# A change to a kernel

A Trainium2 kernel in raw Bass. Each change is traced through the code before it is run; then its result is given, and at the end why.

## The inputs

From the reference program:

~~~python
D_MODEL = 1024
BATCH = 1
SEQ = 512
DEPTH = 2
CTX_LEN = 256
GRID_W = 64
D_MIX = D_MODEL
D_CONV = D_MIX // 2
CONV_WIDTH = 31
H_MLSTM = 4
D_MLSTM = D_MIX - D_CONV
HD_MLSTM = D_MLSTM // H_MLSTM
MLSTM_CHUNK = 64
N_GATES = 4
EVEN_IN = 2 * D_CONV + 4 * D_MLSTM + N_GATES * H_MLSTM
D_POOL = D_MIX // 4
POOL_WINDOWS = (2, 4, 8, 16)
POOL_GROUP = D_POOL // len(POOL_WINDOWS)
HEAD_DIM = 128
N_Q_HEADS = (D_MIX - D_POOL) // HEAD_DIM
N_KV_HEADS = 2
Q_PER_KV = N_Q_HEADS // N_KV_HEADS
D_Q = N_Q_HEADS * HEAD_DIM
D_KV = N_KV_HEADS * HEAD_DIM
ODD_IN = D_POOL + D_Q + 2 * D_KV
Q_BLOCK = 128
ROPE_THETA = 10000.0
D_FF = 256 * ((8 * D_MODEL // 3 + 255) // 256)
FFN_CONV_WIDTH = 3
N_EVEN = (DEPTH + 1) // 2
N_ODD = DEPTH // 2
EPS = 1e-6
ADA_STD = 0.5
kernel_name = 'hybrid_conv_mlstm_pool_gqa_dit_block'
~~~

The reference program's inputs, by name, type and shape:

~~~text
x: float32 [1, 512, 1024]
c: float32 [1, 1024]
ctx: float32 [1, 256, 1024]
c_ctx: float32 [1024]
ada_w: float32 [2, 1024, 6144]
ada_b: float32 [2, 6144]
mix_pre_g: float32 [2, 1024]
mix_post_g: float32 [2, 1024]
ffn_pre_g: float32 [2, 1024]
ffn_post_g: float32 [2, 1024]
ffn_w_in: float32 [2, 1024, 5632]
ffn_conv_w: float32 [2, 3, 2816]
ffn_w_out: float32 [2, 2816, 1024]
even_w_in: float32 [1, 1024, 3088]
even_w_out: float32 [1, 1024, 1024]
conv_dw_w: float32 [1, 31, 512]
conv_ln_g: float32 [1, 512]
conv_ln_b: float32 [1, 512]
mlstm_gate_b: float32 [1, 4, 4]
mlstm_norm_g: float32 [1, 512]
odd_w_in: float32 [1, 1024, 1536]
odd_w_out: float32 [1, 1024, 1024]
pool_w: float32 [1, 4, 64, 64]
pool_scale: float32 [1, 256]
q_norm_g: float32 [1, 128]
k_norm_g: float32 [1, 128]
~~~

## The kernel

This version passes the check below. Parts that the changes do not touch are left out, as marked.

~~~python
from collections import namedtuple
from contextlib import ExitStack
import numpy as np
import concourse.bass as bass
from concourse import mybir
F32 = mybir.dt.float32
F32R = mybir.dt.float32r
ALU = mybir.AluOpType
ACT = mybir.ActivationFunctionType
AX = mybir.AxisListType
P = 128
D = 1024
KD = D // P
LAT = 512
CTX = 256
T = LAT + CTX
NT = T // P
NL = LAT // P
EPS = 1e-6
D_FF = 2816
FT = D_FF // P
TAPS = 31
HEADS = 4
HD = 128
GATE_COL = 3072
VW = HD + 1
N_VECTORS = 19
N_Q, N_KV = 6, 2
WINDOWS = (2, 4, 8, 16)
FFN_GROUPS = (8, 8, 6)
SEGS = {T: ((0, LAT), (LAT, T)), LAT: ((0, LAT),)}
HALF = TAPS // 2
U_LAT, U_CTX = HALF, 2 * HALF + LAT
# ... lines 34 to 41 left out
class Steps:
    def __init__(self, eng, sem):
        self.eng, self.sem, self.count, self.reg, self.per, self.first = eng, sem, 0, None, 0, 0
    def done(self, ins):
        self.count += 1
        ins.then_inc(self.sem, 1)
        return self.value()
    def value(self):
        return self.count if self.reg is None else self.reg * self.per + self.count
    def wait(self, value=None):
        self.eng.wait_ge(self.sem, self.value() if value is None else value)
# ... lines 53 to 57 left out
        self.reg = None
# ... lines 59 to 66 stand in the diff
        for g, size in enumerate(FFN_GROUPS):
            order += [(f"up{l}{g}", size, 2), (f"down{l}{g}", 1, size)]
# ... lines 69 to 76 left out
    for name, nt, ktiles in (("out0", NT, KD), ("down00", NT, 8), ("down01", NT, 8), ("down02", NT, 6),
                             ("out1", NL, KD), ("down10", NL, 8), ("down11", NL, 8), ("down12", NL, 6)):
# ... lines 79 to 86 left out
EDGES = ("out0", "down02", "out1", "down12")
# ... lines 88 to 95 left out
BESIDE = {"out0": (2, 0, 8), "down00": (10, 0, 10)}
# ... lines 97 to 111 left out
TOUCHES = [[(q, d, t) for q in range(NT) for _, (d, t0, t1) in STEPS[q] for t in range(t0 // P, t1 // P)
# ... lines 113 to 122 stand in the diff
    ctx = ExitStack()
    with ctx:
        used = {}
        def sem(name):
            if name not in used:
                used[name] = ctx.enter_context(nc.semaphore(name))
            return used[name]
# ... lines 130 to 132 left out
        def place(name, shape, dt=F32, offset=None):
            size = int(np.prod(shape[1:])) * (2 if dt == mybir.dt.bfloat16 else 4)
            if offset is None:
                offset = at[0]
                at[0] += (size + 31) // 32 * 32
                assert at[0] <= top, (name, at[0] - top)
            assert offset + size <= top, name
            return nc.alloc_sbuf_tensor_at(name, shape, dt, offset=offset)
        x = place("x", [P, NT, D])
        H0 = at[0]
        h_hi = place("h_hi", [P, KD, T], F32R)
        h_lo = place("h_lo", [P, KD, T], F32R)
# ... lines 145 to 150 left out
        ident = place("ident", [P, P])
        ones = place("ones", [P, P])
# ... lines 153 to 157 left out
        cond = place("cond", [P, KD, 2])
        small = place("small", [P, 72])
        st, yroot, xroot = (small[:, 12 * q:12 * q + 12].rearrange("p (q j) -> p q j", q=2) for q in range(3))
        ysq = small[:, 36:48].rearrange("p (j q) -> p j q", q=2)
        xsq, eps, gate_b, mark = small[:, 48:54], small[:, 54:55], small[:, 55:57], small[:, 57:69]
        ADA = at[0]
        ada_w = place("ada_w", [P, 4, 2, 512])
        ada_acc = place("ada_acc", [P, 512])
        A0 = at[0]
        ARENA = top // 32 * 32 - A0
        assert ARENA >= 83960, ARENA
        qkov = place("qkov", [P, 16, T], offset=A0)
        negM = place("negM", [P, 2, 2, T], offset=A0 + 8 * T * 4)
        sig_b = place("sig_b", [P, 4, T], offset=A0 + 8 * T * 4)
        v_tok = place("v_tok", [P, NT, HEADS, VW], offset=A0 + 49152)
# ... lines 173 to 187 stand in the diff
        hid_hi = place("hid_hi", [P, 8, T], F32R, offset=A0)
        hid_lo = place("hid_lo", [P, 8, T], F32R, offset=A0 + 24576)
# ... lines 190 to 227 left out
        acc = ctx.enter_context(nc.psum_tensor("acc", [P, 2, 2, 2 * 512], F32))
        m_dram = nc.dram_tensor("m_rows", (2, HEADS, T), F32, kind="Internal").ap()
# ... lines 230 to 235 left out
        unit_done = sem("unit_done")
        set_free = [sem("set0_free"), sem("set1_free")]
        ada_full = [sem(f"ada_full{q}") for q in range(4)]
        ada_used, ada_out = sem("ada_used"), sem("ada_out")
# ... lines 240 to 246 stand in the diff
        turned, t_ready, t_other, t_high, h_tile = (sem(n) for n in ("turned", "t_ready", "t_other", "t_high", "h_tile"))
        xt_full, xt_taken, cols_used, cols_taken = (sem(n) for n in ("xt_full", "xt_taken", "cols_used", "cols_taken"))
        gates_set, gates_out, gates_in = sem("gates_set"), sem("gates_out"), sem("gates_in")
        def psum_free(eng, u, i=0):
            eng.wait_ge(set_free[u % 2], u // 2 + 1 + i)
        def psum_full(eng, u, i=0):
            eng.wait_ge(unit_done, u + 1 + 2 * i)
        def psum_read(eng, u, i=0):
            eng.wait_ge(set_free[u % 2], u // 2 + 2 + i)
        def loaded(n, i=0):
            return 16 * (n // 2 + 1) + 32 * i
        w_even = a["even_w_in"][0].rearrange("(k p) n -> p k n", p=P)
# ... lines 259 to 262 left out
        w_ffn_out = [a["ffn_w_out"][l].rearrange("(k p) n -> p k n", p=P) for l in range(2)]
# ... lines 264 to 269 stand in the diff
            if not a:
                return (four + [bank(far, 0, 1), bank(far, 1, 1)])[j]
# ... lines 272 to 301 left out
        def load(sp, n, src, i=0):
# ... lines 303 to 305 left out
        def load_unit(sp, n, w, col, i=0):
            for part in range(2):
                load(sp, n + part, w[:, 4 * part:4 * part + 4, bass.ds(col, 256)], i)
# ... lines 309 to 314 left out
        def load_ada(sp, seq, l, cols, i=0, per=0):
# ... lines 316 to 320 left out
        def _(sp):
# ... lines 322 to 348 left out
            for part in range(2):
                n = G["gate"] + part
                sp.wait_ge(low, n + 3)
                for q, (dst, src) in enumerate(((0, 4), (4, 12), (32, 0), (36, 8))):
                    if q == 3:
                        sp.wait_ge(sem("gate_parts"), 48 * (part + 1))
# ... lines 355 to 362 stand in the diff
                for e in range(first, end):
                    for half in range(2):
                        if e:
                            sp.wait_ge(adam_used, 2 * (e - 1) + half + 1)
                        else:
# ... lines 368 to 385 stand in the diff
                                 allow_slow_non_contiguous=True).then_inc(gates_out, 16)
            def gates_everywhere(row, dst, streams):
                for s in range(streams):
                    sp.dma_start(dst[:, s, :], g_dram[row + s].partition_broadcast(P)).then_inc(gates_in, 16)
            def load_beside(name, w, first, order):
                seq, l, cols = BESIDE[name]
# ... lines 392 to 502 left out
        def product(pe, u, n, rhs, ready, segs=SEGS[T], i=0, ada=None, of=None, halves=(0, 1), amid=None):
            s = u % 2
            psum_free(pe, u, i)
            for part in range(2):
                slot = (n + part) % 4
                pe.wait_ge(low, n + part + 5 + 4 * i)
                for kk in range(4):
                    k = 4 * part + kk
                    ready(k)
                    for m in halves:
                        c = slice(m * P, (m + 1) * P)
                        for q, (w, x_) in enumerate(((w_hi, rhs[0]), (w_hi, rhs[1]), (w_lo, rhs[0]))):
                            for t0, t1 in segs:
                                last = nc.tensor.matmul(acc[:, s, m, t0:t1], w[:, slot, kk, c], x_[:, k, t0:t1],
                                                        start=(k == 0 and q == 0), stop=(k == KD - 1 and q == 2))
                if amid and not part:
                    amid()
            if ada:
                last = ada_columns(pe, u, i, ada, of or sums_of)
            last.then_inc(unit_done, 1)
# ... lines 523 to 605 left out
        def _(pe):
            def always(k):
                pass
            def transpose(dst, src, rows_=P):
                return nc.tensor.transpose(dst, src, ident[0:rows_, 0:rows_])
# ... lines 611 to 652 left out
            for j in range(4):
# ... lines 654 to 703 stand in the diff
                    pe.wait_ge(sem("p_ready"), 16 * hd + e + 1)
                    for t in range(t0 // P, t1 // P):
                        b, c = divmod(6 * d + t, 3)
                        dst = acc[:, 0, b // 2, (b % 2) * 512 + c * VW:(b % 2) * 512 + (c + 1) * VW]
                        last = nc.tensor.matmul(dst, probs[e % 4][:, t * P - t0:t * P - t0 + P], v_tok[:, ORDER[q], hd, :],
                                                start=(q, d, t) == FIRST_TOUCH[b], stop=(q, d, t) == LAST_TOUCH[b],
# ... lines 710 to 716 stand in the diff
                for kk in range(4):
                    last = nc.tensor.matmul(acc[:, 0, 1, c:c + 2], ada_m[:, half, kk, x_ * P:(x_ + 1) * P], cond[:, 4 * half + kk, :],
                                            start=False, stop=(half == 1 and kk == 3), skip_group_check=True)
# ... lines 720 to 726 stand in the diff
                    pending = None
                if z >= 2:
# ... lines 729 to 744 stand in the diff
                        last = transpose(acc[:, 1, z % 2, j * P:(j + 1) * P], h_tok[:, j, :])
                if z < len(ITEMS) - 1:
                    last.then_inc(sem("slot_full"), 1)
                else:
                    last.then_inc(unit_done, 2)
                if pending:
                    if pending[1] == 0 and hd:
# ... lines 752 to 759 stand in the diff
                segs, nt = SEGS[tokens], tokens // P
                for g, off, count, chunks in SEGMENTS[l]:
# ... lines 762 to 773 left out
                    if off + count == FFN_GROUPS[g] // 2:
# ... lines 775 to 781 stand in the diff
# ... lines 782 to 863 left out
            for n in range(N_Q * NL):
# ... lines 865 to 871 left out
                if n + 2 < N_Q * NL:
# ... lines 873 to 879 stand in the diff
                                            pT[:, n % 2, j * P:(j + 1) * P], start=(j == 0), stop=(j == NT - 1))
# ... lines 881 to 887 stand in the diff
            sa = Steps(act, sem("act_step"))
# ... lines 889 to 894 left out
            def unit_high(n, i=0):
                take_high(n, i)
                take_high(n + 1, i)
            def take_ada(l, u, c, i=0):
                bias = (vec0, vec1)[l]
                nv = len(c.vectors)
                for q in range(4):
                    t = 4 * c.cols + q + 4 * c.per_cols * i
                    at_ = 1008 + nv * q
                    dst = mods_flat[:, l, bass.ds(t, 1), :] if nv == 2 else mods_flat[:, l, bass.ds(t, 1), c.vectors[0]]
# ... lines 905 to 913 stand in the diff
                nc.scalar.activation(dst, x[:, j, :], ACT.Square, scale=1.0 / 32, accum_out=xsq[:, j:j + 1]
                                     ).then_inc(sem("x_square"), 1)
                act.wait_ge(sem("x_square"), q + 1)
                nc.scalar.activation(xroot[:, 0, j:j + 1], xsq[:, j:j + 1], ACT.Sqrt, bias=eps[:, 0:1]).then_inc(x_root, 1)
            def tile_half(name, j, l, comp):
                q = TOK[name].chain + j
                s_ = stream(j)
# ... lines 921 to 1063 left out
            nc.scalar.activation(rows[0:8, 0, :], acc[0:8, u % 2, 0, 0:T], ACT.Identity, bias=gate_b[0:8, 0:1]
                                 ).then_inc(set_free[u % 2], 1)
# ... lines 1066 to 1068 left out
            sa.wait()
# ... lines 1070 to 1123 stand in the diff
                    last = nc.scalar.activation(sq_junk[:, j, :], h_tok[:, j, :], ACT.Square, accum_out=hss[:, 0, j:j + 1])
                last.then_inc(sem("hss_ready"), 1)
                act.wait_ge(sem("hss_recip"), hd + 1)
                nc.scalar.activation(hss[:, 1, :], hss[:, 1, :], ACT.Sqrt).then_inc(sem("hss_root"), 1)
            def head_out(hd):
# ... lines 1129 to 1142 stand in the diff
                        if 16 * hd + e == 3:
                            act.wait_ge(sem("conv_done"), 1)
                        if 16 * hd + e >= 4:
                            act.wait_ge(sem("p_used"), 16 * hd + e - 3)
                        nc.scalar.activation(probs[e % 4][:, 0:t1 - t0], negM[:, hd % 2, d, t0:t1], ACT.Exp,
# ... lines 1148 to 1155 stand in the diff
                                             ACT.Abs).then_inc(sem("den_abs"), 1)
# ... lines 1157 to 1219 left out
            nc.scalar.activation(kT[:, :, :], acc[:, u % 2, :, 0:T], ACT.Copy).then_inc(set_free[u % 2], 1)
# ... lines 1221 to 1227 stand in the diff
            nc.scalar.activation(v1[:, 0:4, :], acc[:, u % 2, 0, :].rearrange("p (j c) -> p j c", c=256), ACT.Copy)
            nc.scalar.activation(v1[:, 4:6, :], acc[:, u % 2, 1, 0:512].rearrange("p (j c) -> p j c", c=256), ACT.Copy
                                 ).then_inc(set_free[u % 2], 1)
            act.wait_ge(sem("pool_taken"), 1)
            def pool_high():
                nc.scalar.activation(h_hi[:, 0:2, 0:LAT], ps2[:, :, 0:LAT], ACT.Copy).then_inc(sem("pool_high"), 1)
# ... lines 1234 to 1257 left out
        def _(dve):
            sd = Steps(dve, sem("dve_step"))
            mods_flat = mods[:, :, :, :, :].rearrange("p l c k s -> p l (c k) s")
            def vt(out_, in0, in1, op):
                return nc.vector.tensor_tensor(out_, in0, in1, op)
            def ada_sums(c, of, i=0):
# ... lines 1264 to 1266 left out
                for k in range(KD):
                    if k % 2 == 0:
                        dve.wait_ge(ada_full[k // 2], 16 * (seq + 1) + 16 * c.per_seq * i)
                    for e, x_ in enumerate(c.vectors):
# ... lines 1271 to 1273 left out
                        else:
# ... lines 1275 to 1278 left out
                            ins = nc.vector.scalar_tensor_tensor(of[e], w, scale, of[e], ALU.mult, ALU.add)
# ... lines 1280 to 1287 left out
            def unit_low(n, i=0):
                take_low(n, i)
                take_low(n + 1, i)
# ... lines 1291 to 1295 left out
            def gain_gate(l, comp, col, streams=2):
# ... lines 1297 to 1305 stand in the diff
                sd.wait()
                nc.vector.tensor_scalar(xn[j % 2][:, :], x[:, j, :], xroot[:, 1, j:j + 1], None, ALU.mult).then_inc(xn_ready, 1)
            def tile_half(name, j, l, comp):
                q = TOK[name].chain + j
                s_ = stream(j)
                dve.wait_ge(turned, q + 1)
# ... lines 1312 to 1486 left out
            def conv_tile(t, lows):
                dve.wait_ge(sem("sig_used"), t // 2 + 1)
                dst = conv_u[:, t, HALF:HALF + taps_len]
                for w in range(TAPS):
# ... lines 1491 to 1495 left out
                    else:
                        ins = nc.vector.scalar_tensor_tensor(dst, src, tap, dst, ALU.mult, ALU.add)
# ... lines 1498 to 1530 left out
            sd.wait()
            nc.vector.tensor_scalar(r8[1], r8[1], -1.0, None, ALU.mult)
            nc.vector.tensor_scalar(r8[2], r8[2], -1.0, None, ALU.mult).then_inc(sem("rows_ready"), 1)
# ... lines 1534 to 1559 stand in the diff
                if z < len(ITEMS) - 1:
                    dve.wait_ge(sem("slot_full"), z + 1)
                else:
# ... lines 1563 to 1574 stand in the diff
                    s_tile = ORDER[q]
# ... lines 1576 to 1579 left out
                        dve.wait_ge(sem("e_ready"), e + 1)
# ... lines 1581 to 1586 stand in the diff
                        sd.done(vt(den[:, 1].rearrange("p b c -> p (b c)")[:, 6 * d:6 * d + 6],
                                   den[:, 0].rearrange("p b c -> p (b c)")[:, 6 * d:6 * d + 6],
                                   gcols[:, 2 + d, :, hd + 4 * d], ALU.max))
                    sd.wait()
# ... lines 1591 to 1744 left out
            head_means(4, bank(other, 1, 1), slice(NL * N_Q, 36))
# ... lines 1746 to 1752 stand in the diff
                   acol[:, c:c + NT].unsqueeze(2).to_broadcast([P, NT, P]), ALU.mult).then_inc(
# ... lines 1754 to 1761 left out
            def head_low(hd):
                dve.wait_ge(sem("o_high"), hd + 1)
                c = (hd % 2) * 512
                vt(h_lo[:, 2 + hd, 0:LAT], acc[:, 1, 1, c:c + 512], h_hi[:, 2 + hd, 0:LAT].bitcast(F32), ALU.subtract
                   ).then_inc(h_ready, 1)
            for n in range(N_Q * NL + 1):
# ... lines 1768 to 1783 left out
                if n < N_Q * NL:
                    dve.wait_ge(sem("score_exp"), n + 1)
                    sd.done(nc.vector.reciprocal(arow[:, n, 3:4], arow[:, n, 2:3]))
                    sd.wait()
                    nc.vector.tensor_scalar(ptile[:, n % 2, :], ptile[:, n % 2, :], arow[:, n, 3:4], None, ALU.mult
                                            ).then_inc(sem("pn_ready"), 1)
# ... lines 1790 to 1796 stand in the diff
# ... lines 1797 to 1799 left out
        def _(pool):
            nc.gpsimd.memset(mark[:, 9:10], 0.0).then_inc(low, 4)
            nc.gpsimd.memset(mark[:, 10:11], 0.0).then_inc(ada_used, 4)
            for k in range(KD):
                pool.wait_ge(t_high, k + 1)
# ... lines 1805 to 1822 stand in the diff
                        if t0 <= s_tile * P < t1:
                            pool.wait_ge(sem("e_ready"), 16 * hd + e + 1)
                            block_ = probs[e % 4][:, s_tile * P - t0:s_tile * P - t0 + P]
# ... lines 1826 to 1836 stand in the diff
# ... lines 1837 to 1874 left out
~~~

## The check

Each version is built for the chip and then run in the instruction-level simulator with its race detector on. The run must end, and the outputs must be finite and agree with the reference within bounds. A version can fail by a data race, a semaphore race, a deadlock, NaN or inf, wrong values, a read of memory that it has not written, or a refusal by the build. The simulator fills memory that was never written with NaN and refuses most reads of bytes that still belong to an earlier tile.

## Change 1, to the kernel above

~~~diff
--- before.py
+++ after.py
@@ -59,8 +59,8 @@
 def turns(eng, count):
     return eng.Fori(0, count) if count > 1 else Once()
 def plan():
-    order = [("cond", 1, 0), ("vec", 1, 0), ("xt", 1, 0), ("ada", 1, 0), ("conv", 4, 2), ("gate", 1, 2), ("qkov", 8, 2),
-             ("gcol", 1, 0), ("vt", 3, 0), ("mlstm", 2, 0), ("out0", 1, KD)]
+    order = [("cond", 1, 0), ("vec", 1, 0), ("xt", 1, 0), ("ada", 1, 0), ("conv", 4, 2), ("gate", 1, 2), ("qkov", 7, 2),
+             ("turned", 2, 0), ("o", 1, 2), ("mlstm", 2, 0), ("out0", 1, KD)]
     for l in range(2):
         if l:
             order += [("in1", 4, 2), ("kin", 1, 2), ("vin", 1, 2), ("att", 2, 0), ("out1", 1, KD)]
@@ -113,10 +113,11 @@
             if (6 * d + t) // 3 == b] for b in range(4)]
 FIRST_TOUCH = [x[0] for x in TOUCHES]
 LAST_TOUCH = [x[-1] for x in TOUCHES]
-ITEMS = [("S", 0, 0), ("L", 0, 0), ("S", 0, 1), ("L", 0, 1), ("S", 0, 2), ("L", 0, 2), ("S", 0, 3), ("L", 0, 3),
-         ("S", 0, 4), ("S", 0, 5)]
+ITEMS = [("S", 0, q) for q in range(6)]
 ITEMS += [("X", h - 1, 0) if q == "X" else ("S", h, q) for h in range(1, HEADS) for q in (0, 1, 2, "X", 3, 4, 5)]
 ITEMS += [("X", HEADS - 1, 0)]
+ADA_PARTS = {(0, 4): (0, 1), (0, 5): (2, 3), (2, 1): (0, 1, 2, 3)}
+ADA_PARTS |= {(h, q): (q - 2,) for h in (1, 3) for q in range(2, 6)}
 def build(nc, a, out):
     U, G, N_GRANULES = plan()
     TOK = token_stages()
@@ -173,15 +174,16 @@
         EP0 = A0 + 49152 + 12384
         probs_012 = place("probs_012", [P, 3, LAT], offset=EP0)
         rows = place("rows", [P, 6, T], offset=A0 + 49152)
-        ln_sq = place("ln_sq", [P, 2, T], offset=H0 + 6 * T * 4)
+        ln_sq = [place(f"ln_sq{t}", [P, T], offset=ADA + 8192 + 3072 * t if t < 2 else A0 + 30720 + 3072 * (t - 2))
+                 for t in range(4)]
         U0 = EP0 + 6144
         conv_u = place("conv_u", [P, 5, U_LEN], offset=U0)
-        ln_diag = place("ln_diag", [P, T], offset=ADA + 2048)
+        ln_root = place("ln_root", [P, T], offset=ADA + 2048)
         probs_3 = place("probs_3", [P, LAT], offset=U0 + 4 * U_LEN * 4)
         probs = [probs_012[:, 0, :], probs_012[:, 1, :], probs_012[:, 2, :], probs_3[:, :]]
         h_tok = place("h_tok", [P, NT, P], offset=ADA + 5120)
-        merged = place("merged", [P, T], offset=EP0 + 11264)
-        sq_junk = place("sq_junk", [P, NT, P], offset=EP0 + 14336)
+        merged = place("merged", [P, T], offset=ADA + 8192)
+        sq_junk = place("sq_junk", [P, NT, P], offset=ADA + 11264)
         gcols = place("gcols", [P, 4, NT, 8], offset=ADA)
         den = place("den", [P, 2, 4, 3], offset=ADA + 1024)
         hss = place("hss", [P, 2, NT], offset=ADA + 1280)
@@ -240,7 +242,7 @@
         adam_full = [sem("adam_full0"), sem("adam_full1")]
         adam_used = sem("adam_used")
         h_ready, h0_ready = sem("h_ready"), sem("h0_ready")
-        recip, root, diag_ready = sem("recip"), sem("root"), sem("diag_ready")
+        recip, root = sem("recip"), sem("root")
         tile_full, tile_free, part_used = sem("tile_full"), sem("tile_free"), sem("part_used")
         y_square, y_eps, y_root, y_gated = (sem(n) for n in ("y_square", "y_eps", "y_root", "y_gated"))
         x_new, x_root, x_scale, xn_ready = (sem(n) for n in ("x_new", "x_root", "x_scale", "xn_ready"))
@@ -264,6 +266,9 @@
         w_ada = [a["ada_w"][l].rearrange("(k p) n -> p k n", p=P) for l in range(2)]
         def bank(s_, m, h):
             return acc[:, s_, m, 512 * h:512 * h + 512]
+        def v_bank(j):
+            s_ = (U["turned"] + j // 3) % 2
+            return (bank(s_, 1, 0), bank(s_, 0, 1), bank(s_, 1, 1), bank(s_, 0, 0), bank(s_, 1, 0), bank(s_, 0, 1))[j]
         def tile_bank(name, a, j):
             near, far = U[name] % 2, 1 - U[name] % 2
             four = [bank(near, 0, 0), bank(near, 1, 0), bank(near, 0, 1), bank(near, 1, 1)]
@@ -355,8 +360,13 @@
                     sp.dma_start(raw[:, n % 2, :, dst:dst + 4],
                                  w_even[:, 4 * part:4 * part + 4, GATE_COL + src:GATE_COL + src + 4]
                                  ).then_inc(raw_full[n % 2] if q == 3 else sem("gate_parts"), 16)
-            for j in range(8):
+            for j in range(7):
+                if j == 5:
+                    sp.wait_ge(sem("rows_ready"), 1)
+                    for d in range(2):
+                        sp.dma_start(m_dram[d], rows[4 * d:4 * d + 4, 1 + d, :]).then_inc(sem("m_out"), 16)
                 load_unit(sp, G["qkov"] + 2 * j, w_even, 1024 + 256 * j)
+            load_unit(sp, G["o"], w_even, 1024 + 256 * 7)
             for k in range(4):
                 load_token(sp, "out0", w_even_out, 0, k)
             def load_ada_m(first, end):
@@ -368,18 +378,15 @@
                             sp.wait_ge(low, G["out0"] + 8)
                         sp.dma_start(ada_m[:, half], w_ada[0][:, 4 * half:4 * half + 4, (12 + e) * 256:(13 + e) * 256]
                                      ).then_inc(adam_full[half], 16)
-            sp.wait_ge(sem("rows_ready"), 1)
-            for d in range(2):
-                sp.dma_start(m_dram[d], rows[4 * d:4 * d + 4, 1 + d, :]).then_inc(sem("m_out"), 16)
-            load_ada_m(0, 1)
             sp.wait_ge(sem("m_out"), 32)
-            psum_read(sp, U["vt"] + 2)
+            sp.wait_ge(unit_done, U["turned"] + 2)
             for h in range(HEADS):
+                if h == 1:
+                    sp.wait_ge(sem("ln_var"), 1)
                 if h >= 2:
                     sp.wait_ge(sem("p_used"), 16 * (h - 1))
                 sp.dma_start(negM[:, h % 2], m_dram[:, h, :].partition_broadcast(P)).then_inc(sem(f"m_in{h % 2}"), 16)
-                if h:
-                    load_ada_m(h, h + 1)
+                load_ada_m(h, h + 1)
             def gate_rows(row, l, comp, streams):
                 for s in range(streams):
                     sp.dma_start(g_dram[row + s].rearrange("(k p) -> p k", p=P), mods[:, l, comp, :, s],
@@ -654,50 +661,36 @@
                 product(pe, U["conv"] + j, G["conv"] + 2 * j, h, always if j else lambda k: pe.wait_ge(h0_ready, k + 1),
                         ada=EVEN[j - 1] if j in (1, 2) else None, of=sums_even[j - 1] if j in (1, 2) else None)
             product(pe, U["gate"], G["gate"], h, always, halves=(0,))
-            for j in range(8):
+            for j in range(7):
                 product(pe, U["qkov"] + j, G["qkov"] + 2 * j, h, always)
-            u = U["gcol"]
+            u = U["turned"]
             psum_free(pe, u)
             pe.wait_ge(sem("rows_ready"), 1)
             for x_, row in enumerate((5, 0, 3, 4)):
                 for j in range(NT):
                     c = (x_ * NT + j) * 8
                     last = transpose(acc[:, u % 2, 0, c:c + 8], rows[0:8, row, j * P:(j + 1) * P], 8)
+            for j in range(NT):
+                if j == 3:
+                    last.then_inc(unit_done, 1)
+                    u += 1
+                    psum_free(pe, u)
+                for hd in range(HEADS):
+                    last = transpose(v_bank(j)[:, hd * P:(hd + 1) * P], qkov[:, 8 + hd, j * P:(j + 1) * P])
             last.then_inc(unit_done, 1)
-            for v in range(3):
-                u = U["vt"] + v
-                psum_free(pe, u)
-                for m in range(2):
-                    j = 2 * v + m
-                    for hd in range(HEADS):
-                        last = transpose(acc[:, u % 2, m, hd * P:(hd + 1) * P], qkov[:, 8 + hd, j * P:(j + 1) * P])
-                last.then_inc(unit_done, 1)
-            def conv_cols(tile, j):
-                c = HALF + j * P if j < NL else U_CTX + (j - NL) * P
-                return conv_u[:, tile, c:c + P]
-            def conv_norm_step(step, slot):
-                if step % 2:
-                    pe.wait_ge(diag_ready, 1 + step // 2)
-                    for t0, t1 in SEGS[T]:
-                        last = nc.tensor.matmul(acc[:, 1, slot, t0:t1], ones[:, :], ln_diag[:, t0:t1], start=True, stop=True)
-                    return last
-                for m in range(4):
-                    if step:
-                        pe.wait_ge(sem("ln_sq_ready"), m + 1)
-                    elif not m:
-                        pe.wait_ge(sem("conv_done"), 1)
-                    for j in range(NT):
-                        src = ln_sq[:, m % 2, j * P:(j + 1) * P] if step else conv_cols(m, j)
-                        last = nc.tensor.matmul(acc[:, 1, slot, j:j + 1], src, ones[:, 0:1], start=(m == 0 and j == 0),
-                                                stop=(m == 3 and j == NT - 1), skip_group_check=True)
-                    if step and m < 3:
-                        last.then_inc(sem("ln_sq_used"), 1)
+            def spread_sums(src, slot, ready):
+                for t in range(4):
+                    ready(t)
+                    for (t0, t1), c in zip(SEGS[T], (HALF, U_CTX)):
+                        last = nc.tensor.matmul(acc[:, 1, slot, t0:t1], ones[:, :], src(t, t0, t1, c),
+                                                start=(t == 0), stop=(t == 3))
                 return last
-            LN_READ = ((sem("ln_cols"), 1), (sem("conv_centred"), 4), (sem("ln_cols"), 2), (sem("conv_normed"), 4))
+            def conv_mean():
+                psum_free(pe, U["mlstm"])
+                pe.wait_ge(sem("conv_done"), 1)
+                spread_sums(lambda t, t0, t1, c: conv_u[:, t, c:c + t1 - t0], 0, always).then_inc(sem("ln_mean"), 1)
+            product(pe, U["o"], G["o"], h, always, amid=conv_mean)
             u = U["mlstm"]
-            psum_free(pe, u)
-            psum_free(pe, u + 1)
-            psum_read(pe, U["vt"] + 2)
             pe.wait_ge(sem("v_ones"), 1)
             def weigh(hd, q):
                 for e, (d, t0, t1) in STEPS[q]:
@@ -710,7 +703,7 @@
                                                 skip_group_check=True)
                     last.then_inc(sem("p_used"), 1)
             def ada_part(hd, q):
-                x_, half = divmod(q - 2, 2)
+                x_, half = divmod(q, 2)
                 c = 944 + 4 * hd + 2 * x_
                 if not x_:
                     pe.wait_ge(adam_full[half], 16 * (hd + 1))
@@ -720,7 +713,6 @@
                 if x_:
                     last.then_inc(adam_used, 1)
             pending = None
-            pe.wait_ge(sem("qkov_ready"), 1)
             for z, (kind, hd, q) in enumerate(ITEMS):
                 if kind == "X" and pending:
                     weigh(*pending)
@@ -729,16 +721,16 @@
                     was, of, q_ = ITEMS[z - 2]
                     if was == "S":
                         pe.wait_ge(sem("p_ready"), 16 * of + STEPS[q_][-1][0] + 1)
-                    elif was == "L":
-                        pe.wait_ge(*LN_READ[q_])
                     else:
                         pe.wait_ge(sem("merged_ready"), of + 1)
+                elif not z:
+                    pe.wait_ge(sem("conv_centred"), 4)
+                else:
+                    pe.wait_ge(sem("ln_rooted"), 1)
                 if kind == "S":
                     for t0, t1 in (SEGS[T] if ORDER[q] >= NL else SEGS[LAT]):
                         last = nc.tensor.matmul(acc[:, 1, z % 2, t0:t1], qkov[:, 4 + hd, ORDER[q] * P:(ORDER[q] + 1) * P],
                                                 qkov[:, hd, t0:t1], start=True, stop=True)
-                elif kind == "L":
-                    last = conv_norm_step(q, z % 2)
                 else:
                     pe.wait_ge(sem("hn_ready"), hd + 1)
                     for j in range(NT):
@@ -752,8 +744,13 @@
                         pe.wait_ge(sem("sums_read"), hd)
                     weigh(*pending)
                 pending = (hd, q) if kind == "S" else None
-                if kind == "S" and q >= 2:
-                    ada_part(hd, q)
+                if not z:
+                    spread_sums(lambda t, t0, t1, c: ln_sq[t][:, t0:t1], 1, lambda t: pe.wait_ge(sem("ln_sq_ready"), t + 1)
+                                ).then_inc(sem("ln_var"), 1)
+                    psum_free(pe, U["mlstm"] + 1)
+                if kind == "S":
+                    for part in ADA_PARTS.get((hd, q), ()):
+                        ada_part(hd, part)
             def tile_wait(name, e):
                 pe.wait_ge(h_tile, TOK[name].chain + 2 * e + 2)
             def ffn(l, edge, tokens):
@@ -775,7 +772,7 @@
                         hid0 = sum(FFN_GROUPS[:g]) // 2 + FT // 2 * l
                         token_products(pe, f"down{l}{g}", (hid_hi, hid_lo),
                                        lambda k: pe.wait_ge(sem("hid_ready"), hid0 + k // 2 + 1))
-            token_products(pe, "out0", h, lambda k: pe.wait_ge(h_ready, k + 1))
+            token_products(pe, "out0", h, lambda k: pe.wait_ge(sem("conv_low") if k < 4 else h_ready, k % 4 + 1))
             ffn(0, "out0", T)
             first_products(pe, U["in1"], G["in1"], h, [(0, 256), (256, 512)], lambda e: tile_wait("down02", e),
                            lambda e: turn(pe, "down02", NT - 2 + e) if e < 2 else None)
@@ -873,7 +870,7 @@
                     scores(n + 2)
                 pe.wait_ge(sem("pT_ready"), n + 1)
                 if hd >= 2 and i == 0:
-                    pe.wait_ge(h_ready, KD + 2 + hd - 1)
+                    pe.wait_ge(h_ready, HEADS + 2 + hd - 1)
                 c = (hd % 2) * 512 + i * P
                 for j in range(NT):
                     last = nc.tensor.matmul(acc[:, 1, 1, c:c + P], v1[:, j, (hd // 3) * HD:(hd // 3 + 1) * HD],
@@ -881,7 +878,7 @@
                 if n < N_Q * NL - 1:
                     last.then_inc(sem("pv_done"), 1)
             last.then_inc(unit_done, 2)
-            token_products(pe, "out1", h, lambda k: pe.wait_ge(h_ready, KD + k + 1))
+            token_products(pe, "out1", h, lambda k: pe.wait_ge(h_ready, HEADS + k + 1))
             ffn(1, "out1", LAT)
         @block.scalar
         def _(act):
@@ -905,9 +902,6 @@
                     src = acc[:, u % 2, 0, at_:at_ + nv]
                     last = nc.scalar.activation(dst, src.unsqueeze(1) if nv == 2 else src, ACT.Identity, bias=bias[:, bass.ds(t, 1)])
                 last.then_inc(ada_out, 1)
-            def roots(idx, nt):
-                act.wait_ge(recip, idx)
-                nc.scalar.activation(st[:, 1, 0:nt], st[:, 0, 0:nt], ACT.Sqrt).then_inc(root, 1)
             def x_squares(j, q, dst):
                 if q:
                     act.wait_ge(sem("x_square"), q)
@@ -1070,54 +1064,54 @@
             sa.done(nc.scalar.activation(rows[0:8, 1, :], rows[0:8, 1, :], ACT.Exp, scale=-1.0))
             sa.wait()
             nc.scalar.activation(rows[0:8, 1, :], rows[0:8, 1, :], ACT.Ln, bias=1.0).then_inc(sem("gate_log"), 1)
-            for j in range(8):
+            for j in range(7):
                 if j == 4:
                     act.wait_ge(sem("sig_used"), 2)
                 u = U["qkov"] + j
                 psum_full(act, u)
-                nc.scalar.activation(qkov[:, 2 * j:2 * j + 2, :], acc[:, u % 2, :, 0:T], ACT.Copy
+                nc.scalar.activation(qkov[:, 2 * j:2 * j + 2, :], acc[:, u % 2, :, 0:T], ACT.Sigmoid if j == 6 else ACT.Copy
                                      ).then_inc(set_free[u % 2], 1)
-                if j == 7:
-                    psum_read(act, u)
-                    nc.scalar.activation(qkov[:, 12:16, :], qkov[:, 12:16, :], ACT.Sigmoid).then_inc(sem("qkov_ready"), 1)
-                unit_high(G["qkov"] + 2 * j + 4)
-            u = U["gcol"]
+                if j < 6:
+                    unit_high(G["qkov"] + 2 * j + 4)
+            u = U["turned"]
+            act.wait_ge(sem("m_out"), 32)
+            for half in range(2):
+                psum_full(act, u + half)
+                if not half:
+                    nc.scalar.activation(gcols[:, :].rearrange("p x j r -> p (x j r)"), acc[:, u % 2, 0, 0:192], ACT.Copy)
+                for j in range(3 * half, 3 * half + 3):
+                    last = nc.scalar.activation(v_tok[:, j, :, 0:HD], v_bank(j).rearrange("p (h d) -> p h d", h=HEADS), ACT.Copy)
+                last.then_inc(set_free[(u + half) % 2], 1)
+            unit_high(G["qkov"] + 2 * 6 + 4)
+            conv_segs = tuple(zip(SEGS[T], (HALF, U_CTX)))
+            for t in range(4):
+                act.wait_ge(sem("conv_centred"), t + 1)
+                for (t0, t1), c in conv_segs:
+                    last = nc.scalar.activation(ln_sq[t][:, t0:t1], conv_u[:, t, c:c + t1 - t0], ACT.Square)
+                last.then_inc(sem("ln_sq_ready"), 1)
+            u = U["o"]
             psum_full(act, u)
-            nc.scalar.activation(gcols[:, 0:2].rearrange("p x j r -> p (x j r)"), acc[:, u % 2, 0, 0:96], ACT.Copy)
-            nc.scalar.activation(gcols[:, 2:4].rearrange("p x j r -> p (x j r)"), acc[:, u % 2, 0, 96:192], ACT.Exp,
-                                 scale=-1.0).then_inc(set_free[u % 2], 1)
-            act.wait_ge(sem("m_out"), 32)
-            for v in range(3):
-                u = U["vt"] + v
-                psum_full(act, u)
-                for m in range(2):
-                    last = nc.scalar.activation(v_tok[:, 2 * v + m, :, 0:HD],
-                                                acc[:, u % 2, m, 0:512].rearrange("p (h d) -> p h d", h=HEADS), ACT.Copy)
-                last.then_inc(set_free[u % 2], 1)
-            conv_segs = tuple(zip(SEGS[T], (HALF, U_CTX)))
-            def conv_norm_squares():
-                for t in range(4):
-                    act.wait_ge(sem("conv_centred"), t + 1)
-                    if t >= 2:
-                        act.wait_ge(sem("ln_sq_used"), t - 1)
-                    for (t0, t1), c in conv_segs:
-                        last = nc.scalar.activation(ln_sq[:, t % 2, t0:t1], conv_u[:, t, c:c + t1 - t0], ACT.Square)
-                    last.then_inc(sem("ln_sq_ready"), 1)
-            def conv_norm_out():
+            nc.scalar.activation(qkov[:, 14:16, :], acc[:, u % 2, :, 0:T], ACT.Sigmoid).then_inc(set_free[u % 2], 1)
+            nc.scalar.activation(gcols[:, 2:4], gcols[:, 2:4], ACT.Exp, scale=-1.0)
+            def conv_root():
+                act.wait_ge(sem("ln_var"), 1)
+                for t0, t1 in SEGS[T]:
+                    last = nc.scalar.activation(ln_root[:, t0:t1], acc[:, 1, 1, t0:t1], ACT.Sqrt, scale=1.0 / 512, bias=eps[:, 0:1])
+                last.then_inc(sem("ln_rooted"), 1)
+            def conv_silu():
                 for t in range(4):
                     act.wait_ge(sem("conv_normed"), t + 1)
                     for (t0, t1), c in conv_segs:
                         last = nc.scalar.activation(conv_u[:, t, c:c + t1 - t0], conv_u[:, t, c:c + t1 - t0], ACT.Silu,
                                                     bias=vec0[:, 84 + t:85 + t], scale=vec0[:, 80 + t:81 + t])
                     sa.done(last)
-                    sa.wait()
-                    for (t0, t1), c in conv_segs:
-                        last = nc.scalar.activation(h_hi[:, t, t0:t1], conv_u[:, t, c:c + t1 - t0], ACT.Copy)
-                    last.then_inc(sem("mix_high"), 1)
+            def conv_high(t):
+                sa.wait()
+                for (t0, t1), c in conv_segs:
+                    last = nc.scalar.activation(h_hi[:, t, t0:t1], conv_u[:, t, c:c + t1 - t0], ACT.Copy)
+                last.then_inc(sem("conv_high"), 1)
             def finish(hd):
                 act.wait_ge(sem("sums_read"), hd + 1)
-                if not hd:
-                    act.wait_ge(h_ready, 4)
                 for j in range(NT):
                     if hd and not j:
                         act.wait_ge(sem("hss_ready"), hd)
@@ -1129,14 +1123,7 @@
                 act.wait_ge(sem("merged_ready"), hd + 1)
                 nc.scalar.activation(h_hi[:, 4 + hd, :], merged[:, :], ACT.Copy).then_inc(sem("mix_high"), 1)
             for kind, hd, q in ITEMS:
-                if kind == "L":
-                    if q == 1:
-                        conv_norm_squares()
-                    elif q == 2:
-                        roots(1, NT)
-                    elif q == 3:
-                        conv_norm_out()
-                elif kind == "S":
+                if kind == "S":
                     if q == 0:
                         act.wait_ge(sem(f"m_in{hd % 2}"), 16 * (hd // 2 + 1))
                     for e, (d, t0, t1) in STEPS[q]:
@@ -1148,8 +1135,16 @@
                                              bias=gcols[:, d, ORDER[q], hd + 4 * d:hd + 4 * d + 1]).then_inc(sem("e_ready"), 1)
                     if q == 0 and hd:
                         finish(hd - 1)
+                    if (hd, q) == (0, 0):
+                        conv_root()
+                    if (hd, q) == (0, 1):
+                        unit_high(G["o"] + 4)
+                    if (hd, q) == (2, 0):
+                        conv_silu()
                     if q == 3 and hd:
                         head_out(hd - 1)
+                    if hd == 2 and q >= 2:
+                        conv_high(q - 2)
                     if q == 5:
                         act.wait_ge(sem("p_used"), 16 * (hd + 1))
                         nc.scalar.activation(den[:, 0], acc[:, 0].rearrange("p m (b c) -> p (m b) c", b=2)[:, :, HD:3 * VW:VW],
@@ -1221,7 +1216,7 @@
             psum_read(act, u)
             square_heads(N_Q, N_Q + N_KV)
             unit_high(G["kin"] + 4)
-            act.wait_ge(recip, 2)
+            act.wait_ge(recip, 1)
             nc.scalar.activation(acol[:, :], acol[:, :], ACT.Sqrt).then_inc(root, 1)
             u = U["vin"]
             psum_full(act, u)
@@ -1297,9 +1292,6 @@
                 for s in range(streams):
                     last = vt(mods[:, l, comp, :, s], mods[:, l, comp, :, s], (vec1 if l else vec0)[:, col:col + KD], ALU.mult)
                 return last
-            def to_diagonals(dst, cols, nt, signal):
-                vt(dst[:, 0:nt * P].rearrange("p (j t) -> p j t", t=P), ident[:, :].unsqueeze(1).to_broadcast([P, nt, P]),
-                   cols[:, 0:nt].unsqueeze(2).to_broadcast([P, nt, P]), ALU.mult).then_inc(signal, 1)
             def x_normed(j, q):
                 dve.wait_ge(x_root, q + 1)
                 sd.done(nc.vector.reciprocal(xroot[:, 1, j:j + 1], xroot[:, 0, j:j + 1]))
@@ -1534,26 +1526,32 @@
             unit_low(18)
             conv_tile(2, {13: 20, 29: 22})
             conv_tile(3, {13: 24, 29: 26})
-            unit_low(28)
             nc.vector.tensor_copy(mark[:, 2:3], ident[:, 0:1]).then_inc(sem("conv_done"), 1)
             conv_segs = tuple(zip(SEGS[T], (HALF, U_CTX)))
-            def conv_norm(step, slot):
-                if step % 2 == 0:
-                    scale_, add = 1.0 / 512, (EPS if step else 0.0)
-                    nc.vector.tensor_scalar(st[:, 0 if step else 1, 0:NT], acc[:, 1, slot, 0:NT], scale_, add, ALU.mult, ALU.add
-                                            ).then_inc(sem("ln_cols"), 1)
-                    dve.wait_ge(sem("ln_cols"), 1 + step // 2)
-                    if step:
-                        nc.vector.reciprocal(st[:, 0, 0:NT], st[:, 0, 0:NT]).then_inc(recip, 1)
-                        dve.wait_ge(root, 1)
-                    to_diagonals(ln_diag, st[:, 1], NT, diag_ready)
-                    return
-                op, signal = ((ALU.subtract, sem("conv_centred")), (ALU.mult, sem("conv_normed")))[step // 2]
-                for t in range(4):
-                    for (t0, t1), c in conv_segs:
-                        x_ = conv_u[:, t, c:c + t1 - t0]
-                        last = vt(x_, x_, acc[:, 1, slot, t0:t1], op)
-                    last.then_inc(signal, 1)
+            dve.wait_ge(sem("ln_mean"), 1)
+            for t in range(4):
+                for (t0, t1), c in conv_segs:
+                    x_ = conv_u[:, t, c:c + t1 - t0]
+                    last = nc.vector.scalar_tensor_tensor(x_, acc[:, 1, 0, t0:t1], -1.0 / 512, x_, ALU.mult, ALU.add)
+                last.then_inc(sem("conv_centred"), 1)
+            def conv_inverse(c):
+                dve.wait_ge(sem("ln_rooted"), 1)
+                sd.done(nc.vector.reciprocal(ln_root[:, c:c + 256], ln_root[:, c:c + 256]))
+            def conv_normed(t):
+                sd.wait()
+                dve.wait_ge(sem("ln_sq_ready"), 4)
+                for (t0, t1), c in conv_segs:
+                    x_ = conv_u[:, t, c:c + t1 - t0]
+                    last = vt(x_, x_, ln_root[:, t0:t1], ALU.mult)
+                last.then_inc(sem("conv_normed"), 1)
+            def conv_low(t):
+                dve.wait_ge(sem("conv_high"), t + 1)
+                for (t0, t1), c in conv_segs:
+                    last = vt(h_lo[:, t, t0:t1], conv_u[:, t, c:c + t1 - t0], h_hi[:, t, t0:t1].bitcast(F32), ALU.subtract)
+                last.then_inc(sem("conv_low"), 1)
+            def head_low(hd):
+                dve.wait_ge(sem("mix_high"), hd + 1)
+                vt(h_lo[:, 4 + hd, :], merged[:, :], h_hi[:, 4 + hd, :].bitcast(F32), ALU.subtract).then_inc(h_ready, 1)
             scale = float(HD) ** -0.5
             masked = 0
             for z, (kind, hd, q) in enumerate(ITEMS):
@@ -1563,12 +1561,11 @@
                     psum_full(dve, U["mlstm"] + 1)
                 if kind == "X":
                     if hd:
-                        dve.wait_ge(h_ready, 4 + hd)
+                        dve.wait_ge(h_ready, hd)
                     nc.vector.scalar_tensor_tensor(merged[:, :], acc[:, 1, z % 2, 0:T], vec0[:, 88 + hd:89 + hd],
                                                    qkov[:, 12 + hd, :], ALU.mult, ALU.mult).then_inc(sem("merged_ready"), 1)
-                    continue
-                if kind == "L":
-                    conv_norm(q, z % 2)
+                    if hd == HEADS - 1:
+                        head_low(hd)
                     continue
                 for e, (d, t0, t1) in STEPS[q]:
                     e += 16 * hd
@@ -1581,6 +1578,18 @@
                     p_ = probs[e % 4][:, 0:t1 - t0]
                     nc.vector.scalar_tensor_tensor(p_, acc[:, 1, z % 2, t0:t1], scale, p_, ALU.mult, ALU.mult
                                                    ).then_inc(sem("p_ready"), 1)
+                if hd == 0 and q in (2, 3, 4):
+                    conv_inverse(256 * (q - 2))
+                if (hd, q) == (0, 1):
+                    unit_low(28)
+                if hd == 1 and q in (1, 2, 3, 4):
+                    conv_normed(q - 1)
+                if hd and q == 4:
+                    head_low(hd - 1)
+                if hd == 2 and q in (3, 4):
+                    conv_low(q - 3)
+                if hd == 3 and q in (1, 2):
+                    conv_low(q + 1)
                 if q == 5:
                     dve.wait_ge(sem("den_abs"), hd + 1)
                     for d in range(2):
@@ -1746,7 +1755,7 @@
             dve.wait_ge(sem("sums_taken"), 4)
             nc.vector.reciprocal(acol[:, :], acol[:, :]).then_inc(recip, 1)
             rotary(3, own, 0)
-            dve.wait_ge(root, 2)
+            dve.wait_ge(root, 1)
             for m in range(2):
                 c = NL * N_Q + NT * m
                 vt(adiag[:, m, :].rearrange("p (j t) -> p j t", t=P), ident[:, :].unsqueeze(1).to_broadcast([P, NT, P]),
@@ -1790,7 +1799,7 @@
                     if n % NL == 2 and n > NL:
                         head_low(n // NL - 1)
             head_low(N_Q - 1)
-            dve.wait_ge(h_ready, 2 * KD)
+            dve.wait_ge(h_ready, HEADS + KD)
             nc.vector.tensor_copy(mark[:, 7:8], ident[:, 0:1]).then_inc(set_free[0], 1)
             nc.vector.tensor_copy(mark[:, 8:9], ident[:, 0:1]).then_inc(set_free[1], 1)
             edge("out1", 1, 3, 80)
@@ -1805,18 +1814,10 @@
                 nc.gpsimd.tensor_tensor(h_lo[:, k, :], xT[:, k, :], h_hi[:, k, :].bitcast(F32), ALU.subtract).then_inc(h0_ready, 1)
             pool.wait_ge(h0_ready, KD)
             nc.gpsimd.memset(conv_u[:, :, :], 0.0).then_inc(sem("conv_zero"), 1)
-            pool.wait_ge(unit_done, U["gcol"] + 1)
+            pool.wait_ge(unit_done, U["turned"] + 1)
             pool.wait_ge(sem("m_out"), 32)
             nc.gpsimd.memset(v_tok[:, :, :, HD:VW], 1.0).then_inc(sem("v_ones"), 1)
             for kind, hd, q in ITEMS:
-                if kind == "L":
-                    for t in range(4 if q == 3 else 0):
-                        pool.wait_ge(sem("mix_high"), t + 1)
-                        for (t0, t1), c in zip(SEGS[T], (HALF, U_CTX)):
-                            last = nc.gpsimd.tensor_tensor(h_lo[:, t, t0:t1], conv_u[:, t, c:c + t1 - t0],
-                                                           h_hi[:, t, t0:t1].bitcast(F32), ALU.subtract)
-                        last.then_inc(h_ready, 1)
-                    continue
                 if kind == "S":
                     s_tile = ORDER[q]
                     for e, (d, t0, t1) in STEPS[q]:
@@ -1826,11 +1827,6 @@
                             sign = -1 if d else 1
                             nc.gpsimd.affine_select(out=block_, in_=block_, compare_op=ALU.is_ge, fill=0.0, base=0,
                                                     pattern=[[sign, P]], channel_multiplier=-sign).then_inc(sem("e_masked"), 1)
-                of = hd - 1 if (kind, q) == ("S", 3) else hd if (kind, hd) == ("X", HEADS - 1) else -1
-                if of >= 0:
-                    pool.wait_ge(sem("mix_high"), 5 + of)
-                    nc.gpsimd.tensor_tensor(h_lo[:, 4 + of, :], merged[:, :], h_hi[:, 4 + of, :].bitcast(F32), ALU.subtract
-                                            ).then_inc(h_ready, 1)
             def edge(name):
                 t = TOK[name]
                 for j in range(t.nt):
~~~

### Trace

1. Hunks in order.
- plan: qkov 8→7 units; gcol and vt become "turned" (2); "o" is new. ITEMS loses its L entries; ADA_PARTS is new.
- Buffers: four ln_sq tiles, two at ADA+8192 and +11264, two at A0+30720 and +33792; ln_root at ADA+2048; merged ADA+8192; sq_junk ADA+11264.
- v_bank is new; diag_ready goes.
- SP: the m_dram stores move before unit 5; negM and ada_m loads are reordered; ln_var guards h=1.
- PE: turned, conv_mean inside product o, spread_sums, ada_part timing, out0 waits.
- ACT: turned evacuation, squares, root, silu, conv_high.
- DVE: centring, inverse, normed, conv_low, head_low; root and h_ready thresholds.
- Pool: the low halves leave it.

2. Units. cond 0, vec 1, xt 2, ada 3, conv 4-7, gate 8, qkov 9-15, turned 16-17, o 18, mlstm 19-20, out0 21. Before, mlstm was 21-22 and out0 23. Parity is kept, so `acc[:, 1]` still belongs to mlstm and `acc[:, 0]` to mlstm+1. unit_done: o brings 19, and the last item adds 2 for 21, the value `psum_full(dve, U["mlstm"] + 1)` needs.

3. Granules: conv 0-7, gate 8-9, qkov 10-23, o 24-25, out0 26-29. Highs on ACT: 14+2j for j<6 ends at 24; then 26 after turned; `unit_high(G["o"] + 4)` is 28. Lows on DVE: 18, 20, 22, 24, 26, then 28 at (0,1). Four weight slots put 28 on the slot of 24, which product o consumes. Could conv_done wait on o? Only 26 and 27 precede conv_done, on slots of 22 and 23, used by qkov unit 6. Moving `unit_low(28)` behind breaks that possible cycle.

4. SP before unit 5. `sp.wait_ge(sem("rows_ready"), 1)` precedes the load of granule 20. DVE raises rows_ready before `unit_low(18)`, so it needs granules through 17 only, and gate_log comes from ACT before its j loop. ACT j=3 may block for granule 20, but nothing visible before rows_ready needs that. No cycle.

5. Turned. Bank (s,0,0) holds 192 gate columns. v_bank gives j=0..2 (1,0),(0,1),(1,1) in set 0, and j=3..5 (0,0),(1,0),(0,1) in set 1. All are distinct, each 512 columns. v tiles 8-11 come from units 13 and 14; `psum_free` for unit 15 covers 13, and for unit 16 covers 14. ACT waits m_out 32 and unit 16 before v_tok overwrites rows; the row transposes precede that unit_done. Pool waits the same two before its ones.

6. gcols in place. ACT copies, then runs `nc.scalar.activation(gcols[:, 2:4], ...)` on the same engine. Same-engine order does not make a read safe on its own. The chain is set_free of unit 17, `psum_free(pe, U["mlstm"])`, ln_mean, conv_centred, ACT's wait. The copy is complete before the Exp.

7. conv_mean. It writes set 1, slot 0, after unit 17 is free and conv_done. Segments 0:512 and 512:768 are two banks, each started at t=0. Product o is in set 0, so the `first_mm` zero regions (the Trainium skill's PSUM page: bank by quadrant) do not meet. DVE centres with -1/512 over 4·128 channels; it has one PSUM input. conv_tile writes are ordered by conv_done and ln_mean.

8. Squares. ln_sq[2] and [3] lie over v tiles 10, 11 and negM slot 1 (A0+30720 to 36864). ACT has waited for unit 17, so PE has read v. negM slot 0 ends at A0+30720. h=1 waits ln_var, after PE's reads. ln_sq[0] and [1] end at ADA+14336, within ada_w; DVE's earlier reads of ada_w precede conv_centred.

9. First items. z=0 waits conv_centred 4 before score slot 0. The variance goes to slot 1, then PE waits for unit 18 to leave set 0. z=1 waits ln_rooted. ACT raises it after item (0,0); could that item need p_used first? The sixteen steps over six tiles are in an unprinted table. The head's layout suggests two per latent tile and four per context tile, so the first item stays at e≤3 and needs none. z=2 waits p_ready of item 0.

10. ada_part. (0,4) runs parts 0,1 and (0,5) runs 2,3, raising adam_used to 2. SP then loads e=1. Head 1 uses q=2..5, giving 4. SP h=2 passes p_used 16, loads e=2; PE uses all four parts at (2,1), giving 6; then e=3 loads. adam_full thresholds are 16, 32, 48, 64. Load e=0 waits low 34, which DVE makes at (0,1).
Could a start clear a half-finished sum in bank 3? At (2,1) the four parts are adjacent, so a clear before or after leaves the data. For head 0 the parts run later than in the old q=2..5 pattern, so after that head's first touch. Columns 944-959 miss the 899 limit of the outputs.

11. Normalise. conv_inverse covers 0, 256, 512 at (0,2..4). conv_normed at (1,1..4) runs `sd.wait()` and waits ln_sq_ready 4, so both the ln_root read and the overwrite of conv_u are ordered. ln_root is sqrt(sum/512+eps), then inverted: the right factor. ACT silu at (2,0) follows finish(1), whose sums_read 2 comes after DVE (1,5). conv_high at (2,2..5) has `sa.wait()`. conv_low 0,1 at (2,3),(2,4) and 2,3 at (3,1),(3,2) each wait on an earlier ACT item. ACT's waits before each Exp need p_used only from earlier items, since no step list exceeds four on that reading; likely no loop.

12. merged. X(hd) waits h_ready hd; head_low(hd-1) ran at (hd,4), after ACT's head_out at (hd,3). The last X calls head_low(3) at once, waiting mix_high 4; ACT's final head_out is unprinted but needs only merged_ready. Dropping `act.wait_ge(h_ready, 4)` fits, as merged and sq_junk no longer lie on conv_u. Tile 4 of conv_u holds probs_3; tiles 0-3 stay live.

13. Counts. out0 takes conv_low 1-4 and h_ready 1-4. Later thresholds fall from KD to HEADS: HEADS+2+hd-1, HEADS+k+1, HEADS+KD. recip and root drop from 2 to 1 since the conv user went. The sigmoid tiles 12-15 are read at X behind hn_ready, which DVE raises after its wait on hss_root, later on ACT. Any h_ready wait in lines 1591-1744 is left out.

14. Next ada_w load. merged at ADA+8192 is read by DVE after the last unit_done. The load for "out0" in BESIDE has its guard in unprinted SP lines, so this remains the open point. gate_rows reads mods built from the ada columns, which suggests a DVE signal after the loop, but the line is not shown.

15. Weighing. No printed line gives a fault. The riskiest new access is ln_sq[2:4] against negM slot 1, closed by `sp.wait_ge(sem("ln_var"), 1)`. The remaining risk is merged against the later ada_w load, a race if anything. The forecast is a pass.

Verdict before the run: it passes the check (chance of passing: 77 in 100).

### Result

The version passed the check.

## Why change 1 passed

A near version deadlocked:

~~~text
DeadlockException: Deadlock detected!
simulate(): machine quiescent with 29 timeline(s) still parked — deadlock:
  core 0 I-10240: parked on SemWait { wait: SyncWait { sync_type: semaphore, id: 119, ant_name: Some("w_high"), wait_mode: sem_ge_imm, wait_value: Some(27), wait_reg: None }, receive_overhead_ns: 7 }
  core 0 I-12781: parked on SemWait { wait: SyncWait { sync_type: semaphore, id: 166, ant_name: Some("m_out"), wait_mode: sem_ge_imm, wait_value: Some(32), wait_reg: None }, receive_overhead_ns: 35 }
[cut]
~~~

From that version to this one (the hunks that bear on the fault; 3 others are left out):

~~~diff
--- before.py
+++ after.py
@@ -117,5 +117,5 @@
 ITEMS += [("X", h - 1, 0) if q == "X" else ("S", h, q) for h in range(1, HEADS) for q in (0, 1, 2, "X", 3, 4, 5)]
 ITEMS += [("X", HEADS - 1, 0)]
-ADA_PARTS = {(0, 3): (0,), (0, 4): (1,), (0, 5): (2, 3), (2, 1): (0, 1, 2, 3)}
+ADA_PARTS = {(0, 4): (0, 1), (0, 5): (2, 3), (2, 1): (0, 1, 2, 3)}
 ADA_PARTS |= {(h, q): (q - 2,) for h in (1, 3) for q in range(2, 6)}
 def build(nc, a, out):
@@ -362,4 +362,8 @@
                                  ).then_inc(raw_full[n % 2] if q == 3 else sem("gate_parts"), 16)
             for j in range(7):
+                if j == 5:
+                    sp.wait_ge(sem("rows_ready"), 1)
+                    for d in range(2):
+                        sp.dma_start(m_dram[d], rows[4 * d:4 * d + 4, 1 + d, :]).then_inc(sem("m_out"), 16)
                 load_unit(sp, G["qkov"] + 2 * j, w_even, 1024 + 256 * j)
             load_unit(sp, G["o"], w_even, 1024 + 256 * 7)
@@ -375,7 +379,4 @@
                         sp.dma_start(ada_m[:, half], w_ada[0][:, 4 * half:4 * half + 4, (12 + e) * 256:(13 + e) * 256]
                                      ).then_inc(adam_full[half], 16)
-            sp.wait_ge(sem("rows_ready"), 1)
-            for d in range(2):
-                sp.dma_start(m_dram[d], rows[4 * d:4 * d + 4, 1 + d, :]).then_inc(sem("m_out"), 16)
             sp.wait_ge(sem("m_out"), 32)
             sp.wait_ge(unit_done, U["turned"] + 2)
@@ -1586,5 +1581,5 @@
                 if hd == 0 and q in (2, 3, 4):
                     conv_inverse(256 * (q - 2))
-                if (hd, q) == (0, 5):
+                if (hd, q) == (0, 1):
                     unit_low(28)
                 if hd == 1 and q in (1, 2, 3, 4):
~~~

SP, ACT and DVE could most easily have locked each other. After the copies of "turned", ACT runs `unit_high(G["qkov"] + 2 * 6 + 4)`, granules 26 and 27, behind `act.wait_ge(sem("m_out"), 32)`. The near version issued the m_dram stores only after the four `load_token(sp, "out0", w_even_out, 0, k)` calls, granules 26 to 29. `raw` is indexed by `n % 2`, so granule 28 needs granule 26 taken first. ACT would take it only after m_out, and m_out needed SP to get past that load. The message names both ends: w_high at 27, one more than granule 26, and m_out at 32. Which engine held the w_high wait is not printed; likely DVE or SP, since the lines of load and take_low are left out.

Here `if j == 5:` puts the stores ahead of granule 20. Their wait, rows_ready, is raised before `unit_low(18)`, so it needs nothing beyond granule 17.

The code shows a second cycle in the near version, not run on its own. PE at (0, 3) wanted ada_m, whose load waits `low` 34. `unit_low(28)` stood at DVE (0, 5), which needs slot_full 6 from PE. Now it stands at (0, 1), with part 0 at (0, 4).

The deciding rule comes from the code: each in-order queue stops at its wait. The message confirms the first cycle.

On a chip. No chip run of this version is shown, and a pass in the simulator leaves that open.

The trace in hindsight. The forecast was right. Step 4 came closest to the deciding point: it showed that the early stores need granules through 17 only. It did not say that ACT's granules 26 and 27 sit behind the m_out wait, which the early stores let pass. Step 10 gave the wait on low 34 and its source at (0,1), but did not test it against PE's first ada_part.

Step 10 is false in "the parts run later than in the old q=2..5 pattern": parts 0, 1 and 2 moved later, while part 3 stays at (0,5). Step 3 gives out0 granules 26-29. The plan entry `("out0", 1, KD)` gives it eight, 26 to 33, if its third field counts granules per unit as in the other entries; 26 to 29 are only the four that SP loads ahead.

Step 9 guessed the unprinted step table. Steps 12, 13 and 14 leaned on left-out lines: the final head_out, other h_ready waits and the ada_w load guard. The pass shows no race, deadlock or wrong value there in the simulator.

To carry over. When DMA stores move within a queue that also loads through a small ring, list every engine that waits on those stores and check that no load ahead of them needs a ring slot which such an engine frees only after its wait. When a consumer of a later load moves, check the same for the step that lets that load start.
